# Rework of the NSA attention inner loop: engine used for probability scaling, order of the key-block groups, and position of the compressed-branch matmuls in the output accumulation

A Trainium2 kernel in Tile, reviewed for correctness before it was run.

## The reference

~~~python
import jax, jax.numpy as jnp
from jax import lax
import numpy as np
D_MODEL = 1024
BATCH = 1
SEQ = 512
DEPTH = 2
HEAD_DIM = 64
NSA_HEADS = 8
NSA_KV_GROUPS = 2
NSA_HPG = NSA_HEADS // NSA_KV_GROUPS
CMP_LEN = 32
CMP_STRIDE = 16
CMP_HIDDEN = 256
SEL_BLOCK = 64
SEL_TOPK = 16
WINDOW = 512
NSA_QBLOCK = 64
FORCE_BONUS = 1e4
GLA_HEADS = 4
GLA_DK = 32
GLA_DV = 64
GLA_RANK = 16
GLA_TAU = 16.0
GLA_CHUNK = 64
SG_GROUPS = 4
SG_CH = 64
SG_CHUNK = 128
NSA_W = NSA_HEADS * HEAD_DIM
GLA_W = GLA_HEADS * GLA_DV
SG_W = SG_GROUPS * SG_CH
D_MIX = NSA_W + GLA_W + SG_W
KV_W = NSA_KV_GROUPS * HEAD_DIM
IN_SIZES = (NSA_W, KV_W, KV_W, KV_W, KV_W, KV_W, KV_W, NSA_HEADS * 3,
            GLA_HEADS * GLA_DK, GLA_HEADS * GLA_DK, GLA_W, GLA_RANK, GLA_W, 2 * SG_W)
D_IN = sum(IN_SIZES)
D_FF = -(-8 * D_MODEL // (3 * 256)) * 256
ROPE_THETA = 10000.0
NORM_EPS = 1e-6
kernel_name = "hybrid_nsa_gla_gmlp_trunk"
def rmsnorm(x, g):
    xf = x.astype(jnp.float32)
    y = xf * lax.rsqrt(jnp.mean(xf * xf, axis=-1, keepdims=True) + NORM_EPS)
    return (y * g.astype(jnp.float32)).astype(x.dtype)
def layernorm(x, g, b):
    xf = x.astype(jnp.float32)
    mu = jnp.mean(xf, axis=-1, keepdims=True)
    var = jnp.mean(jnp.square(xf - mu), axis=-1, keepdims=True)
    y = (xf - mu) * lax.rsqrt(var + NORM_EPS)
    return (y * g.astype(jnp.float32) + b.astype(jnp.float32)).astype(x.dtype)
def rope(x, pos):
    half = x.shape[-1] // 2
    inv = 1.0 / (ROPE_THETA ** (jnp.arange(half, dtype=jnp.float32) / half))
    ang = pos[:, None] * inv[None, :]
    cos = jnp.cos(ang)[None, :, None, :]
    sin = jnp.sin(ang)[None, :, None, :]
    xf = x.astype(jnp.float32)
    x1, x2 = xf[..., :half], xf[..., half:]
    return jnp.concatenate([x1 * cos - x2 * sin, x2 * cos + x1 * sin], axis=-1).astype(x.dtype)
def masked_softmax(s, mask):
    s = jnp.where(mask, s.astype(jnp.float32), -jnp.inf)
    m = jnp.max(s, axis=-1, keepdims=True)
    m = jnp.where(jnp.isfinite(m), m, 0.0)
    e = jnp.exp(s - m)
    d = jnp.sum(e, axis=-1, keepdims=True)
    return e / jnp.where(d > 0, d, 1.0)
def compress_blocks(k_raw, pos_emb, w1, w2):
    B, S, G, hd = k_raw.shape
    nc = (S - CMP_LEN) // CMP_STRIDE + 1
    idx = np.arange(nc)[:, None] * CMP_STRIDE + np.arange(CMP_LEN)[None, :]
    blk = k_raw[:, idx] + pos_emb[None, None, :, None, :]
    blk = blk.transpose(0, 1, 3, 2, 4).reshape(B, nc, G, CMP_LEN * hd)
    return jax.nn.gelu(blk @ w1) @ w2
def importance_map(nc, nsb):
    cs = np.arange(nc) * CMP_STRIDE
    ce = cs + CMP_LEN
    bs = np.arange(nsb) * SEL_BLOCK
    be = bs + SEL_BLOCK
    ov = np.clip(np.minimum(ce[:, None], be[None, :]) - np.maximum(cs[:, None], bs[None, :]), 0, None)
    return jnp.asarray(ov / CMP_LEN, jnp.float32)
def nsa_mixer(q, k_cmp_raw, v_cmp_raw, k_slc, v_slc, k_win, v_win, gates,
              cmp_pos_k, cmp_w1_k, cmp_w2_k, cmp_pos_v, cmp_w1_v, cmp_w2_v):
    B, S, _ = q.shape
    G, HPG, hd, QB = NSA_KV_GROUPS, NSA_HPG, HEAD_DIM, NSA_QBLOCK
    pos = jnp.arange(S, dtype=jnp.float32)
    q = rope(q.reshape(B, S, NSA_HEADS, hd), pos).reshape(B, S, G, HPG, hd) * (hd ** -0.5)
    nc = (S - CMP_LEN) // CMP_STRIDE + 1
    cmp_end_np = np.arange(nc) * CMP_STRIDE + CMP_LEN - 1
    kc = compress_blocks(k_cmp_raw.reshape(B, S, G, hd), cmp_pos_k, cmp_w1_k, cmp_w2_k)
    kc = rope(kc, jnp.asarray(cmp_end_np, jnp.float32))
    vc = compress_blocks(v_cmp_raw.reshape(B, S, G, hd), cmp_pos_v, cmp_w1_v, cmp_w2_v)
    cmp_end = jnp.asarray(cmp_end_np, jnp.int32)
    nsb = S // SEL_BLOCK
    topk = min(SEL_TOPK, nsb)
    ks = rope(k_slc.reshape(B, S, G, hd), pos)
    kb = ks.reshape(B, nsb, SEL_BLOCK, G, hd).transpose(0, 3, 1, 2, 4)
    vb = v_slc.reshape(B, nsb, SEL_BLOCK, G, hd).transpose(0, 3, 1, 2, 4)
    imp_map = importance_map(nc, nsb)
    blk_id = jnp.arange(nsb)
    bi = jnp.arange(B)[:, None, None, None]
    gi = jnp.arange(G)[None, :, None, None]
    kw = jnp.pad(rope(k_win.reshape(B, S, G, hd), pos), ((0, 0), (WINDOW, 0), (0, 0), (0, 0)))
    vw = jnp.pad(v_win.reshape(B, S, G, hd), ((0, 0), (WINDOW, 0), (0, 0), (0, 0)))
    gates = jax.nn.sigmoid(gates).reshape(B, S, G, HPG, 3)
    def query_block(i):
        s0 = i * QB
        t = s0 + jnp.arange(QB)
        qb = lax.dynamic_slice_in_dim(q, s0, QB, axis=1)
        gb = lax.dynamic_slice_in_dim(gates, s0, QB, axis=1)
        s = jnp.einsum('bqghd,bcgd->bghqc', qb, kc)
        p_cmp = masked_softmax(s, (cmp_end[None, :] <= t[:, None])[None, None, None])
        o_cmp = jnp.einsum('bghqc,bcgd->bqghd', p_cmp.astype(vc.dtype), vc)
        imp = jnp.einsum('bghqc,cn->bgqn', p_cmp, imp_map)
        tb = t // SEL_BLOCK
        valid = blk_id[None, :] * SEL_BLOCK <= t[:, None]
        forced = (blk_id[None, :] == 0) | (blk_id[None, :] == tb[:, None]) | (blk_id[None, :] == tb[:, None] - 1)
        score = jnp.where(valid, imp + jnp.where(forced, FORCE_BONUS, 0.0), -jnp.inf)
        _, idx = lax.top_k(score, topk)
        ksel = kb[bi, gi, idx].reshape(B, G, QB, topk * SEL_BLOCK, hd)
        vsel = vb[bi, gi, idx].reshape(B, G, QB, topk * SEL_BLOCK, hd)
        tok = (idx[..., None] * SEL_BLOCK + jnp.arange(SEL_BLOCK)).reshape(B, G, 1, QB, topk * SEL_BLOCK)
        s = jnp.einsum('bqghd,bgqmd->bghqm', qb, ksel)
        p = masked_softmax(s, tok <= t[None, None, None, :, None])
        o_slc = jnp.einsum('bghqm,bgqmd->bqghd', p.astype(vsel.dtype), vsel)
        kwb = lax.dynamic_slice_in_dim(kw, s0, WINDOW + QB, axis=1)
        vwb = lax.dynamic_slice_in_dim(vw, s0, WINDOW + QB, axis=1)
        kpos = s0 - WINDOW + jnp.arange(WINDOW + QB)
        wmask = (kpos[None, :] <= t[:, None]) & (kpos[None, :] > t[:, None] - WINDOW) & (kpos[None, :] >= 0)
        s = jnp.einsum('bqghd,bkgd->bghqk', qb, kwb)
        p = masked_softmax(s, wmask[None, None, None])
        o_win = jnp.einsum('bghqk,bkgd->bqghd', p.astype(vwb.dtype), vwb)
        return gb[..., 0:1] * o_cmp + gb[..., 1:2] * o_slc + gb[..., 2:3] * o_win
    out = lax.map(query_block, jnp.arange(S // QB))
    return out.transpose(1, 0, 2, 3, 4, 5).reshape(B, S, NSA_W)
def gla_mixer(q, k, v, a_lr, r, w_up, b_up, norm_g):
    B, S, _ = q.shape
    H, DK, DV, C = GLA_HEADS, GLA_DK, GLA_DV, GLA_CHUNK
    f32 = jnp.float32
    q = q.reshape(B, S, H, DK).astype(f32) * (DK ** -0.5)
    k = k.reshape(B, S, H, DK).astype(f32)
    v = v.reshape(B, S, H, DV).astype(f32)
    g = jax.nn.log_sigmoid((a_lr @ w_up + b_up).astype(f32)).reshape(B, S, H, DK) / GLA_TAU
    n = S // C
    def to_chunks(a):
        return a.reshape(B, n, C, H, a.shape[-1]).transpose(1, 0, 3, 2, 4)
    causal = jnp.tril(jnp.ones((C, C), dtype=bool))
    def step(state, inp):
        qc, kc, vc, gc = inp
        bcum = jnp.cumsum(gc, axis=2)
        o_inter = jnp.einsum('bhck,bhkv->bhcv', qc * jnp.exp(bcum), state)
        diff = bcum[:, :, :, None, :] - bcum[:, :, None, :, :]
        decay = jnp.exp(jnp.where(causal[None, None, :, :, None], diff, -jnp.inf))
        attn = jnp.einsum('bhik,bhjk,bhijk->bhij', qc, kc, decay)
        o_intra = jnp.einsum('bhij,bhjv->bhiv', attn, vc)
        blast = bcum[:, :, -1:, :]
        state = jnp.exp(blast[:, :, 0, :])[..., None] * state + jnp.einsum(
            'bhjk,bhjv->bhkv', kc * jnp.exp(blast - bcum), vc)
        return state, o_inter + o_intra
    state0 = jnp.zeros((B, H, DK, DV), f32)
    _, o = lax.scan(step, state0, (to_chunks(q), to_chunks(k), to_chunks(v), to_chunks(g)))
    o = o.transpose(1, 0, 3, 2, 4).reshape(B, S, H, DV)
    o = rmsnorm(o, norm_g) * jax.nn.silu(r.astype(f32)).reshape(B, S, H, DV)
    return o.reshape(B, S, GLA_W).astype(r.dtype)
def spatial_gating(uv, ln_g, ln_b, w_s, b_s):
    B, S, _ = uv.shape
    nch = S // SG_CHUNK
    u, v = jnp.split(jax.nn.gelu(uv), 2, axis=-1)
    v = layernorm(v, ln_g, ln_b).reshape(B, nch, SG_CHUNK, SG_GROUPS, SG_CH)
    w = jnp.tril(w_s)
    s = jnp.einsum('gij,bnjgc->bnigc', w, v) + b_s.T[None, None, :, :, None]
    out = u.reshape(B, nch, SG_CHUNK, SG_GROUPS, SG_CH) * s
    return out.reshape(B, S, SG_W)
def split_columns(z):
    offs = np.cumsum(IN_SIZES)[:-1]
    return jnp.split(z, [int(o) for o in offs], axis=-1)
def setup_inputs(seed: int = 0) -> dict:
    key = jax.random.key(seed)
    ks = jax.random.split(key, 32)
    L = DEPTH
    res = (2.0 * DEPTH) ** -0.5
    def nrm(k, shape, scale):
        return jax.random.normal(k, shape, jnp.float32) * scale
    def gain(k, shape):
        return 1.0 + nrm(k, shape, 0.02)
    return {
        "x": nrm(ks[0], (BATCH, SEQ, D_MODEL), 1.0),
        "attn_norm": gain(ks[1], (L, D_MODEL)),
        "w_in": nrm(ks[2], (L, D_MODEL, D_IN), D_MODEL ** -0.5),
        "cmp_pos_k": nrm(ks[3], (L, CMP_LEN, HEAD_DIM), 0.1),
        "cmp_w1_k": nrm(ks[4], (L, CMP_LEN * HEAD_DIM, CMP_HIDDEN), (CMP_LEN * HEAD_DIM) ** -0.5),
        "cmp_w2_k": nrm(ks[5], (L, CMP_HIDDEN, HEAD_DIM), CMP_HIDDEN ** -0.5),
        "cmp_pos_v": nrm(ks[6], (L, CMP_LEN, HEAD_DIM), 0.1),
        "cmp_w1_v": nrm(ks[7], (L, CMP_LEN * HEAD_DIM, CMP_HIDDEN), (CMP_LEN * HEAD_DIM) ** -0.5),
        "cmp_w2_v": nrm(ks[8], (L, CMP_HIDDEN, HEAD_DIM), CMP_HIDDEN ** -0.5),
        "gla_w_up": nrm(ks[9], (L, GLA_RANK, GLA_HEADS * GLA_DK), GLA_RANK ** -0.5),
        "gla_b_up": nrm(ks[10], (L, GLA_HEADS * GLA_DK), 0.1),
        "gla_norm": gain(ks[11], (L, GLA_DV)),
        "sg_ln_g": gain(ks[12], (L, SG_W)),
        "sg_ln_b": nrm(ks[13], (L, SG_W), 0.02),
        "sg_w": nrm(ks[14], (L, SG_GROUPS, SG_CHUNK, SG_CHUNK), SG_CHUNK ** -0.5),
        "sg_b": 1.0 + nrm(ks[15], (L, SG_GROUPS, SG_CHUNK), 0.1),
        "w_out": nrm(ks[16], (L, D_MIX, D_MODEL), D_MIX ** -0.5 * res),
        "ffn_norm": gain(ks[17], (L, D_MODEL)),
        "w_gate": nrm(ks[18], (L, D_MODEL, D_FF), D_MODEL ** -0.5),
        "w_up": nrm(ks[19], (L, D_MODEL, D_FF), D_MODEL ** -0.5),
        "w_down": nrm(ks[20], (L, D_FF, D_MODEL), D_FF ** -0.5 * res),
        "final_norm": gain(ks[21], (D_MODEL,)),
    }
def reference(x, attn_norm, w_in, cmp_pos_k, cmp_w1_k, cmp_w2_k, cmp_pos_v, cmp_w1_v, cmp_w2_v,
              gla_w_up, gla_b_up, gla_norm, sg_ln_g, sg_ln_b, sg_w, sg_b, w_out,
              ffn_norm, w_gate, w_up, w_down, final_norm):
    for l in range(DEPTH):
        h = rmsnorm(x, attn_norm[l])
        (q, kc, vc, ksl, vsl, kwn, vwn, gts, gq, gk, gv, ga, gr, uv) = split_columns(h @ w_in[l])
        o_nsa = nsa_mixer(q, kc, vc, ksl, vsl, kwn, vwn, gts,
                          cmp_pos_k[l], cmp_w1_k[l], cmp_w2_k[l], cmp_pos_v[l], cmp_w1_v[l], cmp_w2_v[l])
        o_gla = gla_mixer(gq, gk, gv, ga, gr, gla_w_up[l], gla_b_up[l], gla_norm[l])
        o_sg = spatial_gating(uv, sg_ln_g[l], sg_ln_b[l], sg_w[l], sg_b[l])
        x = x + jnp.concatenate([o_nsa, o_gla.astype(x.dtype), o_sg], axis=-1) @ w_out[l]
        h = rmsnorm(x, ffn_norm[l])
        x = x + (jax.nn.silu(h @ w_gate[l]) * (h @ w_up[l])) @ w_down[l]
    return rmsnorm(x, final_norm)
_drawn_inputs = setup_inputs
def setup_inputs(seed=0):
    import zlib
    import numpy as np
    out = dict(_drawn_inputs(seed))
    spreads = {}
    factors = {'attn_norm': 4.717,
     'cmp_pos_k': 8.0,
     'cmp_pos_v': 12.782,
     'gla_b_up': 5.962,
     'gla_norm': 8.0,
     'sg_ln_g': 8.0,
     'sg_ln_b': 8.0,
     'ffn_norm': 4.949,
     'final_norm': 7.546}
    for name, (base, spread) in spreads.items():
        noise = np.random.default_rng([zlib.crc32(name.encode()), seed]).standard_normal(out[name].shape)
        drawn = base * np.exp(spread * noise) if base else spread * noise
        out[name] = __import__('jax').numpy.asarray(drawn.astype(out[name].dtype))
    for name, factor in factors.items():
        out[name] = (out[name] * factor).astype(out[name].dtype)
    return out
~~~

## The kernel before

This version passed the check below.

Parts that the change does not touch are left out, as marked.

~~~python
import math
from contextlib import ExitStack
import numpy as np
import concourse.bass as bass
import concourse.tile as tile
from concourse import mybir
from concourse._compat import with_exitstack
F32 = mybir.dt.float32
F32R = mybir.dt.float32r
BF16 = mybir.dt.bfloat16
I32 = mybir.dt.int32
U8 = mybir.dt.uint8
AF = mybir.ActivationFunctionType
ALU = mybir.AluOpType
AX = mybir.AxisListType
P = 128
SEQ = 512
D = 1024
L = 2
KT = D // P
NT = SEQ // P
DFF = 2816
NF = DFF // P
H = 8
G = 2
HD = 64
NC_ = 31
GH = 4
DK = 32
DV = 64
EPS = 1e-6
NEG = -1e30
WPRI = 400
WU = (5, 2, 1)
EPRI = 600
EP = {}
JS = 3
XPOOL = (1,)
WPOOL = {}
WSITE = {}
XKP = ()
SORD = (0, 1, 2, 3)
TT = "tttt"
ATAGS = "gggggggg"
OT = "o"
P0B = (3, 3, 2, 2)
PREP = {(0, 0): (("q", 0), ("q", 1)), (0, 1): (("c", 0),), (0, 3): (("d", 0),), (1, 0): (("q", 2),), (2, 0): (("q", 3),), (2, 3): (("c", 1),),
        (4, 0): (("d", 1),)}
NBOTH = 2
ISP = (3,)
ISA = (2,)
PBK = {"g": 2, "s": 3, "t": 2, "o": 1}
JG = ((0,), (1,), (2, 3))
BTAGS = "ggsssgto"
PARTS = ((0, 3), (3, 4), (7, 4))
MBIG, MHI = 2.0 ** 48, 2.0 ** 78
MDIAG = (1, 4, 5, 6)
LEVELS = (64, 32, 16, 8, 4, 2, 1)
C_Q, C_KC, C_VC, C_KS, C_GT, C_GQ, C_GV, C_GA, C_GR, C_UV = (
    0, 512, 640, 768, 1280, 1304, 1560, 1816, 1832, 2088)
def shape_constants():
    half = HD // 2
    inv = (1.0 / (np.float32(10000.0) ** (np.arange(half, dtype=np.float32) / np.float32(half)))).astype(np.float32)
    def rope_tab(pos):
        ang = (pos.astype(np.float32)[:, None] * inv[None, :]).astype(np.float32).astype(np.float64)
# ... lines 66 to 115 left out
    am[:] = np.tile(np.where(i[None, :] < 2 * r64[:, None], MHI, np.where(i[None, :] == 2 * r64[:, None], 1.0, 0.0)), (1, NT))
# ... lines 117 to 126 left out
def trunk_kernel(ctx: ExitStack, tc: tile.TileContext, a, out):
    nc = tc.nc
    sq_d = 1.0 / D
    cp = ctx.enter_context(tc.tile_pool(name="cp", bufs=1))
    wp = ctx.enter_context(tc.tile_pool(name="wp", bufs=1))
    kp = ctx.enter_context(tc.tile_pool(name="kp", bufs=1))
    sm = ctx.enter_context(tc.tile_pool(name="sm", bufs=1))
    pp = ctx.enter_context(tc.tile_pool(name="pp", bufs=1, space=bass.MemoryType.PSUM))
    uid = [0]
    def nm(s):
        uid[0] += 1
        return f"{s}_{uid[0]}"
    PB = PBK
    banks = pp.tile([P, 8, 512], F32, name="banks")
    rings = {"g": [0, 1], "t": [2, 3], "s": [4, 5, 6], "o": [7]}
    taken = {k: 0 for k in rings}
    def psum(tag):
        taken[tag] += 1
        return banks[:, rings[tag][(taken[tag] - 1) % len(rings[tag])], :]
    def small(n, tag, bufs=4, dt=F32):
        return sm.tile([P, n], dt, tag=tag, name=nm(tag), bufs=bufs)
    sm.tile([P, 32], F32, name="pad_sm")
    ident = cp.tile([P, P], F32, name="ident")
    ncf = a["cf"].shape[1]
    cf = cp.tile([P, ncf], F32, name="cf")
    o = 0
    cosb = cf[:, o : o + NT * HD].rearrange("p (t d) -> p t d", t=NT)
    o += NT * HD
    sinb = cf[:, o : o + NT * HD].rearrange("p (t d) -> p t d", t=NT)
    o += NT * HD
    cosc = cf[:, o : o + HD]
    sinc = cf[:, o + HD : o + 2 * HD]
    o += 2 * HD
    triu = cf[:, o : o + P]
    o += P
    hones = cf[:, o : o + GH]
    o += GH
# ... lines 164 to 166 left out
    mb = cp.tile([P, P + NT * 32], BF16, name="mb")
    identb = mb[:, 0:P]
    cmask = mb[:, P:].rearrange("p (t c) -> p t c", t=NT)
    m8 = cp.tile([P, 448 + P], U8, name="m8")
    cp.tile([P, 56], F32, name="pad_cp")
    def load_constants():
        nc.sync.dma_start(cf, a["cf"])
        cmr = wp.tile([P, 1024], F32, tag="raw", name="cmr", bufs=3)
        nc.sync.dma_start(cmr[:, 0 : 448 + 2 * P + NT * 32], a["cm"])
        nc.gpsimd.tensor_copy(mb, cmr[:, 448 + P : 448 + 2 * P + NT * 32])
        nc.gpsimd.tensor_copy(m8, cmr[:, 0 : 448 + P])
    lmask = m8[:, 0:448].rearrange("p (l i) -> p l i", l=7)
    eye8 = m8[:, 448:]
    raw0 = cp.tile([P, 3 * P], F32, name="vec_raw")
# ... lines 181 to 196 left out
    gat = cp.tile([P, 16], F32, name="gat")
    nc.vector.tensor_copy(gat, gps0[:, 0:16])
    warm_up(WU[1])
    vec = cp.tile([P, P], F32, name="vec")
# ... lines 201 to 221 left out
    xT = cp.tile([P, KT, SEQ], F32, name="xT")
# ... lines 223 to 247 left out
    def kt_tile():
        return kp.tile([P, 2, 2, SEQ], F32R, tag="kt", name=nm("kt"), bufs=6)
    def split_scaled(kt, kk, src, gcol):
        last_hi[:] = [nc.scalar.activation(kt[:, kk, 0, :], src, AF.Copy, scale=gcol)]
        nc.vector.scalar_tensor_tensor(kt[:, kk, 1, :], src, gcol, kt[:, kk, 0, :].bitcast(F32),
                                       op0=ALU.mult, op1=ALU.subtract)
# ... lines 254 to 260 left out
    def w_unit(n, loads, pri=WPRI, raw=None, hl=None):
        if raw is None:
            raw = wp.tile([P, 1024], F32, tag="raw", name=nm("raw"), bufs=3)
        loads(raw)
        return w_split(n, raw, pri, hl)
    def w_split(n, raw, pri=WPRI, hl=None):
        if hl is None:
            hl = wp.tile([P, 2, 1024], F32R, tag="hl", name=nm("hl"), bufs=4)
        with tc.high_priority(offset=WSITE.get(wsite[0], pri)):
            last_cast[:] = [nc.scalar.copy(hl[:, 0, 0:n], raw[:, 0:n])]
            e_ = nc.gpsimd if wsite[0] in WPOOL and wsite[1] % WPOOL[wsite[0]][1] in WPOOL[wsite[0]][0] else nc.vector
            wsite[1] += 1
            e_.tensor_tensor(hl[:, 1, 0:n], raw[:, 0:n], hl[:, 0, 0:n].bitcast(F32), op=ALU.subtract)
# ... lines 274 to 280 left out
    def w_split_rows(raw, nk, w):
        return w_split(nk * w, raw, 0)[:, :, 0 : nk * w].rearrange("p s (k c) -> p s k c", k=nk)
    def mm3(ps, lh, ll, rh, rl, start, stop, skip=False):
        nc.tensor.matmul(ps, lh, rh, start=start, stop=False, skip_group_check=skip)
        nc.tensor.matmul(ps, lh, rl, start=False, stop=False, skip_group_check=skip)
        return nc.tensor.matmul(ps, ll, rh, start=False, stop=stop, skip_group_check=skip)
    class Norm:
        def __init__(self):
            self.acc = sm.tile([P, SEQ], F32, tag="nacc", name=nm("nacc"), bufs=1)
            self.n = 0
        def add(self, src):
            if self.n == 0:
                nc.scalar.activation(self.acc, src, AF.Square)
            else:
                s = sm.tile([P, SEQ], F32, tag="nsq", name=nm("nsq"), bufs=1)
                nc.scalar.activation(s, src, AF.Square)
                nc.gpsimd.tensor_tensor(self.acc, self.acc, s, op=ALU.add)
            self.n += 1
        def finish(self, r=None, tag="t"):
# ... lines 300 to 307 left out
        def broadcast(self):
# ... lines 309 to 311 left out
            rb = sm.tile([P, SEQ], F32, tag="rb", name=nm("rb"), bufs=1)
# ... lines 313 to 325 left out
    with tc.tile_pool(name="x0", bufs=1, reuse_waits="tile") as xp:
        rs_ = []
        def big():
            return xp.tile([P, KT, P], F32, tag="xg", name=nm("xg"), bufs=2)
# ... lines 330 to 335 left out
        xs_ = [xp.tile([P, 2, D], F32, name=nm("xr")) for _ in range(2)]
        rs_.extend(xs_[t // 2][:, t % 2, :] for t in range(NT))
        def x_pair(n, c0, c1):
            return nc.sync.dma_start(xs_[n][:, :, c0:c1], a["x"][0, 2 * n * P : (2 * n + 2) * P, c0:c1].rearrange("(t p) c -> p t c", p=P))
        first = x_pair(0, 0, 256)
        er = []
        def e_load(q, k0):
            raw = xp.tile([P, D], F32, name=nm("er"))
# ... lines 344 to 349 left out
        tc.add_manual_dep(held.ins, first.ins.name, mybir.DependencyInfo(mybir.DependencyClass.Sync, mybir.DependencyReason.DATA),
                          reason="first loads alone")
        with tc.issue_after(held.ins):
            x_pair(0, 512, 1024)
            for k0 in (4, 6):
# ... lines 355 to 358 left out
        def turn(n, m0, tag):
# ... lines 360 to 367 left out
            for m in range(2):
                his[:] = [nc.scalar.activation(hls[m][0], srcs[m], AF.Copy, scale=gs[m])]
            for m in range(2):
                los[:] = [nc.vector.scalar_tensor_tensor(hls[m][1], srcs[m], gs[m], hls[m][0].bitcast(F32), op0=ALU.mult, op1=ALU.subtract)]
# ... lines 372 to 374 left out
        def weights(n):
            k0, nk, raw = er[n]
            hl = wp.tile([P, 2, 1024], F32R, tag="hl", name=nm("hl"), bufs=4)
# ... lines 378 to 383 left out
        pw = [psum("g") for _ in range(2)]
        with tc.issue_after(gtr.ins):
            keeps = [turn(0, 0, "s")]
        with tc.issue_after(his[0].ins):
            last = weights(0)
        for n in range(4):
            for p, q in ((0, 0), (1, 0), (0, 1)):
                for kk in range(2):
                    for t in range(2):
                        ins = nc.tensor.matmul(pw[t], xkt[n][:, kk, p, t * P : t * P + P], eu[n][0][:, q, kk, :],
                                               start=n == 0 and p + q + kk == 0, stop=n == 3 and q == 1 and kk == 1)
                with tc.issue_after(ins.ins):
# ... lines 396 to 416 left out
    load_vectors()
    def residual_out(m, ps, gcols, kts, nrm, late=False):
        nc.vector.tensor_tensor(xT[:, m, :], xT[:, m, :], ps, op=ALU.add)
        if nrm is not None:
# ... lines 421 to 424 left out
    class Ops:
        def __init__(self, gcols, kts, fp):
            self.g, self.kts = gcols, kts
            self.a = fp.tile([P, 4, 256], F32, tag="act", name=nm("sa"), bufs=8)
            self.s = fp.tile([P, 4, 256], F32, tag="act", name=nm("sg"), bufs=8)
            self.t = {5: kt_tile(), 6: kt_tile(), 7: fp.tile([P, 2, 2, SEQ], F32R, name=nm("op7"))}
# ... lines 431 to 467 left out
    def mixer(l, norm, xkt, eu=None):
# ... lines 469 to 494 left out
        def proj_one(t, units, width, evac):
# ... lines 496 to 500 left out
            with tc.high_priority(offset=EP.get(wsite[0], EPRI)):
                evac(t, ps)
        def proj_feat(c0, evac, apart=False, between=None):
            us = [w_rows(w_in, k0 * P, 4, c0, 256) for k0 in (0, 4)]
            ps = [psum("g") for _ in range(2)]
# ... lines 506 to 521 left out
        with tc.tile_pool(name=f"mx{l}", bufs=1, reuse_waits="tile") as mp:
            def tmp(n=SEQ, dt=F32):
                return mp.tile([P, SEQ], dt, tag="tmp", name=nm("tmp"), bufs=6)[:, 0:n]
            vst = mp.tile([P, NT, 2, G, 2, HD], F32R, name=nm("vst"))
            kcst = mp.tile([P, 2, G, 32], F32R, name=nm("kcst"))
            vcb = mp.tile([P, G, GH, 2, HD], F32R, name=nm("vcb"))
            gates = mp.tile([P, NT, 32], F32, name=nm("gates"))[:, :, 0:24]
            okt = {}
            gv = mp.tile([P, NT, 256], F32, tag="PT", name=nm("gv"), bufs=3)
            sr = mp.tile([P, NT, 256], F32, tag="PT", name=nm("sr"), bufs=3)
            wup = mp.tile([17, P], F32, name=nm("wup"))
            gn = mp.tile([P, HD], F32, name=nm("gn"))
            with tc.tile_pool(name=f"ma{l}", bufs=1, reuse_waits="tile") as ap:
                uv = ap.tile([P, NT, SEQ], F32, name=nm("uv"))
# ... lines 536 to 552 left out
                wsT = ap.tile([P, 4, P], F32, name=nm("wsT"))
                nc.vector.tensor_tensor(wsT, wps.rearrange("p (g i) -> p g i", g=4),
                                        triu.unsqueeze(1).to_broadcast([P, 4, P]), op=ALU.mult)
                lngb = ap.tile([P, 2, 256], F32, name=nm("lngb"))
# ... lines 557 to 559 left out
                rbk = ap.tile([P, 8, 32], F32, name=nm("rbk"))
# ... lines 561 to 563 left out
                kvR = [ap.tile([P, 8, 66, 2], F32R, name=nm("kvR")) for _ in range(2)]
# ... lines 565 to 607 left out
                def compress(w_i, u):
# ... lines 609 to 611 left out
                    raw = wp.tile([P, 1024], F32, tag="raw", name=nm("raw"), bufs=3)
                    nc.sync.dma_start(raw.rearrange("p (k c) -> p k c", k=4),
                                      a["cmp_w1_" + "kv"[w_i]][l][u * 512 : (u + 1) * 512, :].rearrange("(k p) c -> p k c", p=P))
                    for q in range(2):
                        hl = ap.tile([P, 2, 512], F32R, tag="w1h", name=nm("w1h"), bufs=2)
# ... lines 617 to 626 left out
                def compressed(w_i):
# ... lines 628 to 640 left out
                    w2 = ap.tile([P, 2, HD], F32, tag="w2", name=nm("w2"), bufs=2)
                    qs_.dma_start(w2, a["cmp_w2_" + nmw][l].rearrange("(k p) d -> p k d", p=P))
                    if w_i == 0:
# ... lines 644 to 651 left out
                        kcd = ap.tile([P, 2, HD], F32, name=nm("kcd"))
# ... lines 653 to 662 left out
                    else:
                        hrep = ap.tile([P, 2, G, GH, 32], F32, name=nm("hrep"))
# ... lines 665 to 734 left out
                ghl = [mp.tile([P, SEQ], F32R, tag="qr", name=nm("ghl"), bufs=4) for _ in range(2)]
                split_psum(ghl[0], ghl[1], gd)
                qkT = [mp.tile([P, SEQ], F32, tag="qr", name=nm("gqk"), bufs=4) for _ in range(2)]
# ... lines 738 to 768 left out
            kr = mp.tile([P, NT, 2 * G * HD], F32, name=nm("kr"))
            with tc.tile_pool(name=f"mg{l}", bufs=1, reuse_waits="tile") as gp:
# ... lines 771 to 783 left out
                tsel = gp.tile([P, 9 * P], F32R, name=nm("tsel"))
# ... lines 785 to 788 left out
                diag = gp.tile([P, NT, GH], F32, name=nm("diag"))
                nc.vector.tensor_copy(diag, dps[:, 0:16].rearrange("p (t h) -> p t h", t=NT))
                osb = mp.tile([P, NT, 256], F32, tag="PT", name=nm("osb"), bufs=3)
                state = gp.tile([P, DV], F32, name=nm("state"))
                ats = []
                for n in range(2):
                    ats.append(gp.tile([P, GH, P], F32, name=nm("at")))
# ... lines 796 to 798 left out
                def logits(t, groups):
                    E = Es.get(t)
                    if E is None:
                        E = Es[t] = gp.tile([P, 9, P], F32, tag="E", name=nm("E"), bufs=2)
# ... lines 803 to 809 left out
                def factors(t):
                    E = Es[t]
                    xq = xqs[t] = gp.tile([P, 7, 64], F32, tag="xq", name=nm("xq"), bufs=2)
# ... lines 813 to 824 left out
                def diagonal(t):
                    for h in range(GH):
                        nc.scalar.activation(ats[t % 2][:, h, :], ident, AF.Copy, scale=diag[:, t, h : h + 1])
                def pick(t):
                    at = ats[t % 2]
                    for lv, j, i, c, s in ((0, 0, 64, 0, 64), (1, 0, 32, 0, 32), (1, 64, 96, 32, 32)):
                        nc.scalar.copy(at[j : j + s, :, i : i + s], banks[j : j + s, 2 : 2 + GH, lv * 64 + c : lv * 64 + c + s])
                    for lv in reversed(range(2, 7)):
# ... lines 833 to 836 left out
                        mv = lmask[:, lv, :].rearrange("p (b s) -> p b s", s=s).unsqueeze(1).to_broadcast([P, GH, nb, s])
                        ins = nc.vector.copy_predicated(av, mv, ps.rearrange("p h (b s) -> p h b s", s=s))
                    return ins
                def outputs(t):
                    E, at = Es[t], ats[t % 2]
                    if t:
                        xi = tmp(P)
                        nc.vector.tensor_tensor(xi, E[:, 8, :], qkT[0][:, tks(t)], op=ALU.mult)
                        for h in range(GH):
                            r = slice(DK * h, DK * h + DK)
                            nc.tensor.matmul(banks[:, 2 + h, 0:DV], xi[r], state[r], start=True, stop=False)
                    for h in range(GH):
                        nc.tensor.matmul(banks[:, 2 + h, 0:DV], at[:, h, :], gv[:, t, h * DV : (h + 1) * DV], start=t == 0, stop=True)
                    nc.scalar.copy(osb[:, t, :].rearrange("p (h d) -> p h d", h=GH), banks[:, 2 : 2 + GH, 0:DV])
                def carry(t):
                    E = Es[t]
# ... lines 853 to 862 left out
                    else:
                        new = tmp(DV)
                        nc.scalar.copy(new, sps)
                        nc.vector.scalar_tensor_tensor(state, state, E[:, 8, 127:128], new, op0=ALU.mult, op1=ALU.add)
                with tc.issue_after(logits(0, (0, 1)).ins):
                    diagonal(0)
                factors(0)
                for t in range(NT):
# ... lines 871 to 875 left out
                    for n in range(2):
# ... lines 877 to 879 left out
                        else:
                            proj_one(c, us_b, 512, ev_b)
                        if n == 0 and t < NT - 1:
                            logits(t + 1, (2,))
                            diagonal(t + 1)
                    with tc.high_priority(offset=EPRI):
                        picked = pick(t)
                    if t < NT - 1:
                        with tc.issue_after(picked.ins):
                            factors(t + 1)
                    outputs(t)
                    if t < NT - 1:
                        carry(t)
                osq = gp.tile([P, 16, DV], F32, tag="E", name=nm("osq"), bufs=2)
# ... lines 894 to 903 left out
            with tc.tile_pool(name=f"mt{l}", bufs=1, reuse_waits="tile") as tp_:
                km2 = [tp_.tile([P, 2, SEQ], F32R, name=nm("km2")) for _ in range(G)]
                km1 = [tp_.tile([P, 2, 7, P], F32R, name=nm("km1")) for _ in range(G)]
                qm1 = [tp_.tile([P, SEQ], F32R, name=nm("qm1")) for _ in range(GH)]
                for g in range(G):
                    nc.gpsimd.dma_start(km1[g][64:128].rearrange("p b n c -> p b (n c)"), a["bm"].unsqueeze(1).to_broadcast([64, 2, 7 * P]))
                for n in range(GH):
                    nc.gpsimd.dma_start(qm1[n][64:128], a["am"])
                def prep_k(g, b):
                    kd = tmp()
# ... lines 914 to 932 left out
                def ev_q(t, ps):
                    q3 = ps.rearrange("p (h d) -> p h d", h=H)
                    rc = rq[:, t : t + 1]
                    t1 = mp.tile([P, SEQ], F32, tag="qr", name=nm("qr"), bufs=4)
                    t2 = tmp()
                    a1 = t1.rearrange("p (h d) -> p h d", h=H)
                    a2 = t2.rearrange("p (h d) -> p h d", h=H)
                    nc.vector.scalar_tensor_tensor(a1, q3, rc, cosb[:, t, :].unsqueeze(1).to_broadcast([P, H, 64]),
                                                   op0=ALU.mult, op1=ALU.mult)
                    nc.vector.scalar_tensor_tensor(a2[:, :, 0:32], q3[:, :, 32:64], rc,
                                                   sinb[:, t, 0:32].unsqueeze(1).to_broadcast([P, H, 32]),
                                                   op0=ALU.mult, op1=ALU.mult)
                    nc.vector.scalar_tensor_tensor(a2[:, :, 32:64], q3[:, :, 0:32], rc,
                                                   sinb[:, t, 32:64].unsqueeze(1).to_broadcast([P, H, 32]),
                                                   op0=ALU.mult, op1=ALU.mult)
                    (nc.vector if t == NT - 1 else nc.gpsimd).tensor_tensor(t1, t1, t2, op=ALU.add)
                    qrs.append(t1)
                site("q")
                proj_tok(units(C_Q, 512, (2, 2, 2, 2)), 512, ev_q, inside=lambda: o_transposed(osb, okt[2]))
                qst = [kp.tile([P, GH, SEQ], F32R, tag="kt", name=nm("qst"), bufs=6) for _ in range(G)]
                def prep_q(hp):
# ... lines 954 to 956 left out
                    for hh in range(2):
# ... lines 958 to 961 left out
                        nc.vector.tensor_tensor(q_[64:128], ps[hs, :], q_[0:64].bitcast(F32), op=ALU.subtract)
                pcT, pcs = {}, {}
                def prep_c(g):
                    pc = tmp()
                    pc3 = pc.rearrange("p (a c) -> p a c", c=32)
                    for i2 in range(2):
                        cs = psum("s")
                        cv = cs.rearrange("p (a s c) -> p a s c", s=2, c=32)
                        for a_ in range(8):
                            i, h4 = 2 * i2 + a_ // 4, a_ % 4
                            qs = qst[g][:, h4, i * P : (i + 1) * P]
                            nc.tensor.matmul(cv[:, a_], qs, kcst[:, :, g, :], start=a_ == 0, stop=False, skip_group_check=True)
                        for b_ in range(2):
                            nc.tensor.matmul(cv[:, 4 * b_ : 4 * b_ + 4, 0, :], identb,
                                             cmask[:, 2 * i2 + b_, :].unsqueeze(1).to_broadcast([P, 4, 32]),
                                             start=False, stop=b_ == 1, skip_group_check=True)
                        pv = pc3[:, 8 * i2 : 8 * i2 + 8, :]
                        nc.scalar.copy(pv, cv[:, :, 0, :])
# ... lines 980 to 988 left out
                    nc.vector.reciprocal(cd, cd)
                    gvw = gates.rearrange("p t (h b) -> p t h b", b=3)[:, :, g * GH : (g + 1) * GH, 0]
                    nc.vector.tensor_tensor(cd.rearrange("p (t h) -> p t h", t=NT), cd.rearrange("p (t h) -> p t h", t=NT),
                                            gvw, op=ALU.mult)
                    nc.vector.tensor_tensor(pc3, pc3, cd.unsqueeze(2).to_broadcast([P, 16, 32]), op=ALU.mult)
                    pcs[g] = pc
                def prep_d(g):
# ... lines 996 to 998 left out
                    if g == 0:
                        pt = tp_.tile([P, 2, SEQ], F32R, name=nm("pcT"))
                        pt = [pt[:, 0, :], pt[:, 1, :]]
                    else:
                        pt = [mp.tile([P, SEQ], F32R, tag="qr", name=nm("pcT"), bufs=4) for _ in range(2)]
                    split_psum(pt[0], pt[1], ps)
                    pcT[g] = pt
                def prep(h, at):
                    for f, i in PREP.get((h, at), ()):
                        if f == "q":
                            prep_q(i)
                        elif f == "c":
                            prep_c(i)
                        else:
                            prep_d(i)
                def load_q(h):
                    (nc.gpsimd.tensor_copy if h > 1 else nc.scalar.copy)(qm1[h % GH][0:64], qst[h // GH][0:64, h % GH, :])
                for hp in range(H // 2):
                    if hp % 2 == 0:
# ... lines 1018 to 1020 left out
                    for hh in range(2):
                        h = 2 * hp + hh
                        g, h4 = h // GH, h % GH
                        prep(h, 0)
                        qa = qm1[h % GH]
# ... lines 1026 to 1028 left out
                        O = psum(OT[h % len(OT)])
                        first = True
                        for br in range(2):
                            if br == 1:
                                prep(h, 2)
                            if br == 0:
                                dens = [small(NT, "den", 4) for _ in range(2)]
                                both = []
                                for i in range(NBOTH):
                                    n = P * (i + 1)
                                    S = psum("s")
                                    S3 = S[:, 0 : 2 * n].rearrange("p (b k) -> p b k", b=2)
                                    tk = slice(i * P, (i + 1) * P)
                                    kd = km1[g][:, :, 0:2, :] if i else km1[g][:, :, 6, :]
                                    nc.tensor.matmul(S3, qst[g][:, h4, tk], km2[g][:, :, 0:n], start=True, stop=False)
                                    nc.tensor.matmul(S3, qa[:, tk], kd, start=False, stop=True)
                                    nmx = small(2, "nmx", 8)
                                    nc.vector.tensor_reduce(nmx, S3, axis=AX.X, op=ALU.max, negate=True)
                                    pb = []
                                    for b_ in range(2):
                                        p_ = tp_.tile([P, n], F32, tag=f"P{i}", name=nm("P"), bufs=P0B[i])
# ... lines 1050 to 1052 left out
                                    both.append(pb)
                            den = dens[br]
                            ps_ = [pb[br] for pb in both]
                            for i in range(NBOTH, NT):
                                n = P * (i + 1)
                                S = psum("s")
                                tk = slice(i * P, (i + 1) * P)
                                kd = km1[g][:, br, 0:6, :]
                                kd = kd.rearrange("p (n s) c -> p n s c", s=2)[:, :, 0, :] if i == 2 else kd.rearrange("p (o x) c -> p o x c", o=2)[:, :, 0:3:2, :]
                                nc.tensor.matmul(S[:, 0:n], qst[g][:, h4, tk], km2[g][:, br, 0:n], start=True, stop=False)
                                nc.tensor.matmul(S[:, 0:n], qa[:, tk], kd, start=False, stop=True)
                                nmx = small(1, "nmx", 8)
                                nc.vector.tensor_reduce(nmx, S[:, 0:n], axis=AX.X, op=ALU.max, negate=True)
                                p_ = tp_.tile([P, n], F32, tag=f"P{i}", name=nm("P"), bufs=P0B[i])
                                nc.scalar.activation(p_, S[:, 0:n], AF.Exp, bias=nmx, accum_out=den[:, i : i + 1])
                                ps_.append(p_)
                            if br == 0:
                                prep(h, 1)
                            rc, rr = small(NT, "rc", 4), small(NT, "rr", 4)
                            nc.vector.reciprocal(rc, den)
                            nc.vector.tensor_tensor(rr[:, 0:3], rc[:, 0:3], gates[:, 0:3, 3 * h + 1 + br], op=ALU.mult)
                            scaled = None
                            for i in SORD:
                                if i in ISP:
                                    p3 = nc.gpsimd.tensor_scalar(ps_[i], ps_[i], rc[:, i : i + 1], gates[:, i, 3 * h + 1 + br : 3 * h + 2 + br], op0=ALU.mult, op1=ALU.mult)
                                elif i in ISA:
                                    nc.scalar.activation(ps_[i], ps_[i], AF.Copy, scale=rr[:, i : i + 1])
                                else:
                                    scaled = nc.vector.tensor_scalar(ps_[i], ps_[i], rr[:, i : i + 1], None, op0=ALU.mult)
                            tc.add_manual_dep(p3.ins, scaled.ins.name, mybir.DependencyInfo(mybir.DependencyClass.Sync, mybir.DependencyReason.DATA),
                                              reason="port")
                            for js in JG:
                                T = psum(TT[js[0]])
                                c = 0
                                for j in js:
                                    for i in range(j, NT):
                                        nc.tensor.transpose(T[:, c : c + P], ps_[i][:, j * P : (j + 1) * P], ident)
                                        c += P
                                if js[0] < JS:
                                    pt = mp.tile([P, 2, c], F32R, tag="PT", name=nm("PT"), bufs=3)
                                    split_psum(pt[:, 0, :], pt[:, 1, :], T[:, 0:c])
                                else:
                                    pf = mp.tile([P, c], F32, tag="PT", name=nm("PT"), bufs=3)
                                    nc.scalar.copy(pf, T[:, 0:c])
                                c = 0
                                for j in js:
                                    n = SEQ - j * P
                                    lhs = vst[:, j, br, g].rearrange("p s d -> p (s d)")
                                    if js[0] < JS:
                                        nc.tensor.matmul(O[:, j * P : SEQ], lhs, pt[:, 0, c : c + n], start=first, stop=False)
                                        nc.tensor.matmul(O[:, j * P : SEQ], lhs, pt[:, 1, c : c + n], start=False, stop=False)
                                    else:
                                        nc.tensor.matmul(O[:, j * P : SEQ], lhs.bitcast(F32), pf[:, c : c + n],
                                                         start=False, stop=False)
                                    first = False
                                    c += n
                        prep(h, 3)
                        lhs = vcb[:, g, h4].rearrange("p s d -> p (s d)")
                        hs = slice(64 * hh, 64 * hh + 64)
                        ls = slice(64 - 64 * hh, 128 - 64 * hh)
                        nc.tensor.matmul(O, lhs, pcT[g][0], start=False, stop=False)
                        nc.tensor.matmul(O, lhs, pcT[g][1], start=False, stop=True)
                        nc.scalar.copy(oc[hs, :], O[ls, :])
                        nc.vector.tensor_tensor(oc[hs, :], oc[hs, :], O[hs, :], op=ALU.add)
                    split_psum(kt[:, hp % 2, 0, :], kt[:, hp % 2, 1, :], oc)
            return okt
    def out_proj(l, okt, k0, kts, nrm, tags=None):
        tags = tags or ATAGS
        site("o%d" % k0)
        for mq in range(KT // 2):
            u = w_rows(a["w_out"][l], k0 * P, 4, mq * 256, 256)
            for b in range(2):
                ps = psum(tags[2 * mq + b])
                for kk in range(4):
                    o_ = okt[(k0 + kk) // 2]
                    mm3(ps, u[:, 0, kk, b * P : (b + 1) * P], u[:, 1, kk, b * P : (b + 1) * P],
                        o_[:, kk % 2, 0, :], o_[:, kk % 2, 1, :], kk == 0, kk == 3)
                residual_out(2 * mq + b, ps, g_ffn(l), kts, nrm, mq > 1)
        if nrm is not None:
            with tc.issue_after(last_hi[0].ins):
                for m in range(4, KT):
                    nrm.add(xT[:, m, :])
# ... lines 1135 to 1161 left out
    def finish(l, fp, xt, fl, acts, after):
        nk = len(acts)
        gf = fp.tile([P, D], F32, tag="act", name="gf", bufs=8)
        nc.scalar.dma_start(gf, a["final_norm"].rearrange("(o d) -> o d", o=1).to_broadcast([P, D]))
        us = []
        for k in range(nk):
            hl = kt_tile().rearrange("p a b c -> p a (b c)") if k < 2 else None
            raw = fp.tile([P, 1024], F32, tag="wy", name=nm("wy"), bufs=2) if k < 2 else None
            if k < 2:
                with tc.issue_after(after.ins):
                    us.append(w_rows(a["w_down"][l], fl[k] * P, 1, 0, D, 0, raw, hl)[:, :, 0, :])
            else:
                us.append(w_rows(a["w_down"][l], fl[k] * P, 1, 0, D, 0, raw, hl)[:, :, 0, :])
        for t in range(NT):
# ... lines 1176 to 1188 left out
            ygt = [fp.tile([P, SEQ], F32, tag="ft", name=nm("yg"), bufs=6) for _ in range(2)]
            ys = ygt
            for h, (c0, c1) in enumerate(cuts):
# ... lines 1192 to 1194 left out
                sq = fp.tile([P, SEQ], F32, tag="ft", name=nm("fsq"), bufs=6)
                nc.scalar.activation(sq[:, 0 : c1 - c0], y, AF.Square, accum_out=ss[:, h : h + 1])
                yg = ygt[c0 // 512][:, c0 % 512 : c0 % 512 + c1 - c0]
                (nc.vector if t == NT - 1 else nc.gpsimd).tensor_tensor(yg, y, gf[:, c], op=ALU.mult)
                if h < nh - 1:
                    nc.vector.tensor_scalar(pre, ss[:, 0:1], -0.5 * sq_d, -0.5 * EPS, op0=ALU.mult, op1=ALU.add) if h == 0 else \
# ... lines 1201 to 1204 left out
            rsqrt1(r, v)
            nc.scalar.activation(xt[:, t, 0:512], ys[0], AF.Copy, scale=r)
            nc.sync.dma_start(out[0, tk, 0:512], xt[:, t, 0:512])
            nc.vector.tensor_scalar(xt[:, t, 512:D], ys[1], r, None, op0=ALU.mult)
            nc.scalar.dma_start(out[0, tk, 512:D], xt[:, t, 512:D])
    def ffn(l, fp, norm, kts, ops, kts_next, nrm_next, g_next):
        site("ffn")
        HF = DFF // 2
        def t_():
            return fp.tile([P, SEQ], F32, tag="ft", name=nm("ft"), bufs=6)
        hp_, hn_, cc = small(NT, "rh", 2), small(NT, "rq", 2), small(NT, "cc", 2)
        zb0 = fp.tile([P, KT, SEQ], F32, name=nm("zb"))
# ... lines 1217 to 1224 left out
        def plain_block(fl):
            acts, rb = [], None
            steps = [5, 6, 7, 0]
            def through(pss):
                gx, th, ux = t_(), t_(), t_()
                nc.vector.tensor_tensor(gx, pss[0], rb, op=ALU.mult)
                nc.scalar.activation(th, gx, AF.Tanh, scale=0.5)
                nc.vector.scalar_tensor_tensor(ux, pss[1], 0.5, rb, op0=ALU.mult, op1=ALU.mult)
                nc.vector.tensor_tensor(ux, ux, gx, op=ALU.mult)
                nc.vector.scalar_tensor_tensor(ux, th, 1.0, ux, op0=ALU.add, op1=ALU.mult)
                act = fp.tile([P, 2, SEQ], F32R, tag="act", name=nm("act"), bufs=8)
                split_psum(act[:, 0, :], act[:, 1, :], ux)
                acts.append(act)
            for n, f in enumerate(fl):
# ... lines 1239 to 1246 left out
                for bk in ks:
# ... lines 1248 to 1252 left out
                    x_ = kts[k // 2]
                    ins = mm3(pss[b], us[b][:, 0, k, :], us[b][:, 1, k, :], x_[:, k % 2, 0, :], x_[:, k % 2, 1, :], k == 0, k == KT - 1)
                if n:
                    through(pss)
                else:
                    held = [pss]
                if n and steps:
                    ops.need(steps.pop(0))
            return acts
        def quads(mat, c0, w, copy, use, pri=WPRI):
# ... lines 1263 to 1268 left out
            def raw_(tag, bufs):
                if tag == "raw":
                    return wp.tile([P, 1024], F32, tag="raw", name=nm("raw"), bufs=3)
                return fp.tile([P, 1024], F32, tag=tag, name=nm(tag), bufs=bufs)
# ... lines 1273 to 1281 left out
            def summed(k0, half, k1, half1, tag):
                raws, us = [], []
                for u in range(2):
                    raw = raw_(tag, 2)
                    load(raw, k0, half, u)
                    load(raw, k1, half1, u, nc.gpsimd)
                    raws.append(raw)
                    us.append(view(w_split(2 * w, raw, pri)))
                return raws, us
            def product(i, us, ps, start, stop):
                for tt in range(2):
                    tk = slice(tt * P, (tt + 1) * P)
                    for kt in range(4):
                        u = us[kt // 2][:, :, kt % 2, :]
                        mm3(ps[tt][:, 0:w], ops.at(i, kt, 0)[:, tk], ops.at(i, kt, 1)[:, tk], u[:, 0], u[:, 1],
                            start and kt == 0, stop and kt == 3, True)
            A = [psum("g") for _ in range(2)]
            product(1, plain(0, 0), A, True, True)
            yield
            B = [psum("s") for _ in range(2)]
# ... lines 1302 to 1307 left out
            C = [psum(x) for x in "so"]
# ... lines 1309 to 1312 left out
            for u in range(2):
# ... lines 1314 to 1318 left out
                us.append(view(w_split(2 * w, X[u], pri)))
            product(6, us, A, False, True)
            with tc.high_priority(offset=EPRI):
                c12 = [copy(tt, 1, A[tt][:, 0:w]) for tt in range(2)]
            yield
            _, us = summed(0, 1, 4, 1, "raw")
            product(7, us, A, False, True)
            with tc.high_priority(offset=EPRI):
                for tt in range(2):
                    use(2 + tt, 1, copy(2 + tt, 1, A[tt][:, 0:w]), C[tt][:, 0:w])
            yield
            us = [view(w_split(2 * w, Y[u], pri)) for u in range(2)]
            product(3, us, C, False, True)
            with tc.high_priority(offset=EPRI):
                for tt in range(2):
# ... lines 1334 to 1336 left out
            for u in range(2):
# ... lines 1338 to 1341 left out
                us.append(view(w_split(2 * w, X[u], pri)))
            product(4, us, A, False, True)
            with tc.high_priority(offset=EPRI):
                for tt in range(2):
# ... lines 1346 to 1373 left out
        def turned(n, half):
            f0, nb = parts[n]
            res = []
            for b in range(nb):
# ... lines 1378 to 1380 left out
                act = fp.tile([P, 2, SEQ], F32R, tag="act", name=nm("act"), bufs=8)
                split_psum(act[:, 0, :], act[:, 1, :], ps)
                res.append(act)
            return res
        def down_m(fl, acts, m, nb, w, last=True, early=False):
            def loads(raw):
                for half in range(2):
# ... lines 1388 to 1443 left out
    for l in range(L):
        okt = mixer(l, norm, xkt, eu if l == 0 else None)
        fnorm = Norm()
        with tc.tile_pool(name=f"ff{l}", bufs=1, reuse_waits="tile") as fp:
# ... lines 1448 to 1457 left out
_INS = ['x', 'attn_norm', 'w_in', 'cmp_pos_k', 'cmp_w1_k', 'cmp_w2_k', 'cmp_pos_v', 'cmp_w1_v', 'cmp_w2_v',
        'gla_w_up', 'gla_b_up', 'gla_norm', 'sg_ln_g', 'sg_ln_b', 'sg_w', 'sg_b', 'w_out',
        'ffn_norm', 'w_gate', 'w_up', 'w_down', 'final_norm']
def kernel(**inputs):
# ... lines 1462 to 1468 left out
    for name, arr in srcs.items():
        arrays[f"in_{name}_dram"] = arr
        aps[name] = nc.dram_tensor(f"in_{name}_dram", arr.shape, mybir.dt.from_np(arr.dtype), kind="ExternalInput").ap()
    out = nc.dram_tensor("out_0_dram", (1, SEQ, D), F32, kind="ExternalOutput").ap()
# ... lines 1473 to 1477 left out
~~~

## The change

The softmax scaling of all four query tiles moves to GpSimd as one two-scalar multiply (`rc` times gate). This frees VectorE and ScalarE and removes the `rr` product and the manual port dependency. Tiles are scaled from the largest down, and key-block groups are walked in reverse, so the transposes of tiles 2 and 3 can start before tiles 0 and 1 are scaled. For every head but the first, the compressed-branch matmuls, whose operands are ready early, now open the accumulation in `O`, and the last key-block matmul closes it. A pad in the `sm` pool grows to make up for the dropped `rr` slots.

~~~diff
--- before.py
+++ after.py
@@ -38,17 +38,17 @@
 XPOOL = (1,)
 WPOOL = {}
 WSITE = {}
 XKP = ()
-SORD = (0, 1, 2, 3)
+SORD = (3, 2, 1, 0)
 TT = "tttt"
 ATAGS = "gggggggg"
 OT = "o"
 P0B = (3, 3, 2, 2)
 PREP = {(0, 0): (("q", 0), ("q", 1)), (0, 1): (("c", 0),), (0, 3): (("d", 0),), (1, 0): (("q", 2),), (2, 0): (("q", 3),), (2, 3): (("c", 1),),
         (4, 0): (("d", 1),)}
 NBOTH = 2
-ISP = (3,)
+ISP = (3, 2, 1, 0)
 ISA = (2,)
 PBK = {"g": 2, "s": 3, "t": 2, "o": 1}
 JG = ((0,), (1,), (2, 3))
 BTAGS = "ggsssgto"
@@ -144,9 +144,9 @@
         taken[tag] += 1
         return banks[:, rings[tag][(taken[tag] - 1) % len(rings[tag])], :]
     def small(n, tag, bufs=4, dt=F32):
         return sm.tile([P, n], dt, tag=tag, name=nm(tag), bufs=bufs)
-    sm.tile([P, 32], F32, name="pad_sm")
+    sm.tile([P, 64], F32, name="pad_sm")
     ident = cp.tile([P, P], F32, name="ident")
     ncf = a["cf"].shape[1]
     cf = cp.tile([P, ncf], F32, name="cf")
     o = 0
@@ -1067,22 +1067,14 @@
                                 nc.scalar.activation(p_, S[:, 0:n], AF.Exp, bias=nmx, accum_out=den[:, i : i + 1])
                                 ps_.append(p_)
                             if br == 0:
                                 prep(h, 1)
-                            rc, rr = small(NT, "rc", 4), small(NT, "rr", 4)
+                            rc = small(NT, "rc", 4)
                             nc.vector.reciprocal(rc, den)
-                            nc.vector.tensor_tensor(rr[:, 0:3], rc[:, 0:3], gates[:, 0:3, 3 * h + 1 + br], op=ALU.mult)
-                            scaled = None
                             for i in SORD:
-                                if i in ISP:
-                                    p3 = nc.gpsimd.tensor_scalar(ps_[i], ps_[i], rc[:, i : i + 1], gates[:, i, 3 * h + 1 + br : 3 * h + 2 + br], op0=ALU.mult, op1=ALU.mult)
-                                elif i in ISA:
-                                    nc.scalar.activation(ps_[i], ps_[i], AF.Copy, scale=rr[:, i : i + 1])
-                                else:
-                                    scaled = nc.vector.tensor_scalar(ps_[i], ps_[i], rr[:, i : i + 1], None, op0=ALU.mult)
-                            tc.add_manual_dep(p3.ins, scaled.ins.name, mybir.DependencyInfo(mybir.DependencyClass.Sync, mybir.DependencyReason.DATA),
-                                              reason="port")
-                            for js in JG:
+                                nc.gpsimd.tensor_scalar(ps_[i], ps_[i], rc[:, i : i + 1], gates[:, i, 3 * h + 1 + br : 3 * h + 2 + br], op0=ALU.mult, op1=ALU.mult)
+                            lhc = vcb[:, g, h4].rearrange("p s d -> p (s d)")
+                            for js in (JG if h == 0 and br == 0 else JG[::-1]):
                                 T = psum(TT[js[0]])
                                 c = 0
                                 for j in js:
                                     for i in range(j, NT):
@@ -1093,26 +1085,30 @@
                                     split_psum(pt[:, 0, :], pt[:, 1, :], T[:, 0:c])
                                 else:
                                     pf = mp.tile([P, c], F32, tag="PT", name=nm("PT"), bufs=3)
                                     nc.scalar.copy(pf, T[:, 0:c])
+                                if first and h > 0:
+                                    nc.tensor.matmul(O, lhc, pcT[g][0], start=True, stop=False)
+                                    nc.tensor.matmul(O, lhc, pcT[g][1], start=False, stop=False)
+                                    first = False
                                 c = 0
                                 for j in js:
                                     n = SEQ - j * P
                                     lhs = vst[:, j, br, g].rearrange("p s d -> p (s d)")
                                     if js[0] < JS:
                                         nc.tensor.matmul(O[:, j * P : SEQ], lhs, pt[:, 0, c : c + n], start=first, stop=False)
-                                        nc.tensor.matmul(O[:, j * P : SEQ], lhs, pt[:, 1, c : c + n], start=False, stop=False)
+                                        nc.tensor.matmul(O[:, j * P : SEQ], lhs, pt[:, 1, c : c + n], start=False, stop=h > 0 and br == 1 and j == 0)
                                     else:
                                         nc.tensor.matmul(O[:, j * P : SEQ], lhs.bitcast(F32), pf[:, c : c + n],
                                                          start=False, stop=False)
                                     first = False
                                     c += n
                         prep(h, 3)
-                        lhs = vcb[:, g, h4].rearrange("p s d -> p (s d)")
                         hs = slice(64 * hh, 64 * hh + 64)
                         ls = slice(64 - 64 * hh, 128 - 64 * hh)
-                        nc.tensor.matmul(O, lhs, pcT[g][0], start=False, stop=False)
-                        nc.tensor.matmul(O, lhs, pcT[g][1], start=False, stop=True)
+                        if h == 0:
+                            nc.tensor.matmul(O, lhc, pcT[g][0], start=False, stop=False)
+                            nc.tensor.matmul(O, lhc, pcT[g][1], start=False, stop=True)
                         nc.scalar.copy(oc[hs, :], O[ls, :])
                         nc.vector.tensor_tensor(oc[hs, :], oc[hs, :], O[hs, :], op=ALU.add)
                     split_psum(kt[:, hp % 2, 0, :], kt[:, hp % 2, 1, :], oc)
             return okt
~~~

## The check

The check is the build for the chip, then a run in the instruction-level simulator with its race detector on. The run must end, and the outputs must be finite and agree with the reference within bounds. The ways it can end:

A. it passes
B. a data race: two accesses to the same memory (SBUF, PSUM or DRAM) that nothing orders, a PSUM bank conflict among them
C. a semaphore race: a wait that different increments can meet, or an increment or clear that is not ordered with a wait and can change what the wait sees
D. deadlock or hang: instructions wait on each other for ever, whether the build finds the cycle, the simulator stops, or the run times out
E. NaN or inf turns up in an output or on the way
F. wrong values: finite, but they differ from the reference by more than the check allows
G. a read of memory that was never written or still holds another tile's data, or an access out of bounds
H. the build refuses the kernel: no space, an operand or instruction that the hardware rules do not allow, or a check of the builder such as low-precision accumulation
I. the chip stops the program with an error

## The review, before the run

**Accumulation in `O` (bank 7).** This is the riskiest part, because the reversed groups no longer begin with a full-width matmul.

- Heads 1 to 7: the first group is now `(2, 3)`, whose outputs cover only `O[:, 256:512]` and `O[:, 384:512]`. Before them the code issues `nc.tensor.matmul(O, lhc, pcT[g][0], start=True, stop=False)`. It writes all 512 columns on 128 partitions, so every `has_written` bit it needs is set. `first = False` follows, so no later matmul clears the bits.
- The last matmul for these heads is branch 1, group `(0,)`, second half. It writes `O[:, 0:SEQ]` and carries `stop=h > 0 and br == 1 and j == 0`. That closes the whole bank exactly once.
- Head 0, branch 0 keeps `JG` forward, so `j=0` opens with `start=True` over 512 columns. Branch 1 is reversed with `start=False` throughout. The guarded `if h == 0` pair then adds the compressed term and stops.
- Each head adds the compressed pair exactly once: at the front for `h > 0`, at the end for `h == 0`.
- All groups have `js[0]` of 0, 1 or 2, below `JS = 3`, so the `pf` path, which has no stop, is never taken.

**Is `pcT[g]` ready?** `PREP` runs `("d", 0)` at `(0, 3)`, before head 0's closing pair and before head 1. It runs `("d", 1)` at `(4, 0)`, and `prep(h, 0)` stands at the top of head 4. `prep_c(1)` at `(2, 3)` precedes that. So the moved read always follows the write in code order, and Tile orders the engines. The g=1 `pcT` tiles sit in tag `qr` with the same last head as before.

**Bank reuse between heads.** Head h+1's opening matmul overwrites the bank that `nc.scalar.copy(oc[hs, :], O[ls, :])` and the following vector add read. It is a tracked write after read on `banks`. No visible prep claims the `o` ring mid-head, and the prep points are unchanged.

**Slots and deadlock.** In reverse order `ps_[2]` and `ps_[3]` are read first, and all four tiles are held until group `(0,)`.

- P0 and P1 need two live tiles per head (both branches) against `P0B` of 3.
- P2 and P3 need one per branch against 2.
- In code order all of a head's probability tiles are finished before the next head writes any, so sequential order always fits.
- `PT` still takes one tile per group with 3 slots, each released by its own `O` matmuls. `T` still rotates through banks 2 and 3, three times per branch.

**Scaling.** `nc.gpsimd.tensor_scalar(ps_[i], ps_[i], rc[:, i : i + 1], gates[...])` is the form already used for tile 3. The operands are SBUF fp32 with two `[P, 1]` fp32 scalars, and nothing is in PSUM. `den` columns 0 and 1 come from the `both` pass and 2 and 3 from the loop, so `reciprocal(rc, den)` reads only written data. Exp, reciprocal, in-place scale and transpose form a chain of true dependencies. The removed `add_manual_dep` only kept VectorE and GpSimd off the shared port. The Trainium skill's SBUF page describes that contention as blocking, not corruption.

**Space.** `rr` was 4 slots of 16 bytes. If each is padded to 32 bytes, they make 128 bytes per partition, and the pad grows by 32 fp32, also 128 bytes. The pool would stay the same size unless unseen code still uses tag `rr`.

**Indices.** Group `(2, 3)` packs blocks `(2,2)`, `(2,3)`, `(3,3)` into 384 columns. The consumer advances `c` by 256 and then 128, matching the transposes.

**Numerics.** `(p*rc)*gate` replaces `p*(rc*gate)` on tiles 0 to 2, and the fp32 sum order changes. Both are rounding-level. With 8 blocks and top-k 8 there is no selection to flip.

**Least trusted place.** The `first`/`stop` bookkeeping on `O` deserves the least trust, because head 0 and the other heads now open and close the bank differently. Traced through both cases, it holds. What remains is hidden lines that might still name `p3`, `scaled` or `rr`.

Chances: A 0.90, B 0.01, C 0.01, D 0.03, E 0.01, F 0.02, G 0.01, H 0.01, I 0.00.

Forecast: A

## The result

The version passed the check. It also gave the right result on a Trainium2 chip.

## Which parts matter

Each of these was run through the same check:

- the change without its part at lines 42 to 42 (from `SORD = (0, 1, 2, 3)`) of the kernel before: passed the check
- the change without its part at lines 1103 to 1114 (from `nc.tensor.matmul(O[:, j * P : SEQ], lhs, pt[:, 1, c : c + n], start=Fa`) of the kernel before: gave wrong values ("output 0 (1, 512, 1024): relative error 1.827e-01 (under 2e-2 is asked for); farthest at (0, 181, 247): 8.065046310424805 for -0.450478196144104")

## Why

The bookkeeping on `O` decides this change. `O` comes from `OT = "o"`, whose ring is the single bank 7, so all eight heads accumulate in that bank one after another.

**One compressed term per head.** For `h > 0` the pair sits behind `if first and h > 0:`. `first` is `True` only before a head's first group, so the pair is emitted once, in branch 0. The old closing pair is now under `if h == 0:`. Eight heads therefore give eight pairs.

The run with lines 1103 to 1114 put back shows what this depends on. That part restores the unconditional closing pair and leaves the new opening pair in place, so by the code heads 1 to 7 add `lhc` times `pcT[g]` twice. The run gave wrong values, with a relative error of 1.827e-01 against the 2e-2 asked for. The same part also puts back `stop=False` on the key-block matmul. The run does not separate the two edits, but a doubled term explains a finite wrong sum. The Trainium skill's PSUM page says the last-matmul flag has no observable effect on the chip.

**Opening and closing the bank.** For `h > 0` the opener `nc.tensor.matmul(O, lhc, pcT[g][0], start=True, stop=False)` covers all 512 columns. `first = False` then keeps the key-block matmuls from clearing the bits again. Had that line been left out, the next matmul would have carried `start=True` again. Its output is only columns 256 to 511, but the clear covers the whole bank. On the chip, by the PSUM page's rules, the compressed partial sum would then have been overwritten, in those columns by that matmul and in the others by later ones (not run). The close is `stop=h > 0 and br == 1 and j == 0`. With `JG[::-1]`, block 0 comes last in branch 1, so the stop falls on that head's final write.

**Why head 0 differs.** `pcT` starts as an empty dict and `pcT[0]` is filled by `prep_d(0)` at `prep(0, 3)`, after both branches of head 0. Using the opener there would look up a missing key while the kernel is built (not run). For group 1, `("d", 1)` stands at `(4, 0)` and runs before head 4's opener. Head 0's branch 0 also keeps `JG` forward, so it opens with the full-width block 0.

**Bank reuse between heads.** In code order, head h's `nc.scalar.copy(oc[hs, :], O[ls, :])` and the vector add after it come first. Head h+1's opener comes later and waits for them. On bank 7 those reads wait for matmuls of head h, which come before them in the code, so this reuse makes no cycle.

**Scaling.** Each tile is written (tiles 2 and 3 by the printed `Exp`; the write of tiles 0 and 1 is in omitted lines), scaled in place by `nc.gpsimd.tensor_scalar`, then read by `nc.tensor.transpose`. These are true dependencies on one tile, and Tile orders them. The dropped manual edge, marked `"port"`, protected no data. VectorE and GpSimd share an SBUF port pair that the Trainium skill's SBUF page describes as an exclusive lock: the loser blocks.

`SORD` only sets the order in which four independent tiles are scaled. The run with the old order passed, so correctness does not rest on it.

**Not settled.** No run isolates the larger `pad_sm`, the moved scaling or the reversed group order. Whether the pad was needed for space is open, and so is any gain in speed.

## On a chip

A simulator pass leaves open how the chip's own PSUM bits, engine timing and shared SBUF port behave under the new order; here the result states that a Trainium2 run also gave the right output. That rests on the result alone, with no chip log shown. Whether the change is faster on the chip rests on nothing shown.

## The review in hindsight

The forecast was right. The deciding step was the count "Each head adds the compressed pair exactly once: at the front for `h > 0`, at the end for `h == 0`." The run with the closing part put back breaks that count and fails on values. The review also placed its least trust in the `first`/`stop` bookkeeping on `O`, the one area where a run with a part left out failed.

The check that `pcT[g]` is filled in code order before the moved read closed the other serious suspicion. It explains why head 0 needs its own path.

On the chip, by the PSUM page's rules, one argument is stronger than the sum needs. The review treats the narrow first group as dangerous and rests safety on the opener writing all 512 columns. By the PSUM rules a `start=True` matmul clears the bits of the whole bank in the 32-partition quadrants it writes, and later matmuls overwrite where a bit is clear. An opener with fewer columns that still writes all 128 partitions would therefore still sum correctly by those rules (not run here). Of the `first` flag and the moved pair, the sum needs one start per head, placed first, and one compressed pair per head. The review checked both, so the forecast does not suffer.

## What to carry to other kernels

When a term of a PSUM accumulation moves from the end of a group to its front, count its matmuls per loop trip on every path, the special first trip included: leaving the old copy in place gave finite wrong values here. Where the group has its bank to itself, check also that its first matmul, and no later one, starts it, and that this matmul writes every 32-partition quadrant the group uses, because a start clears the bits of the whole bank in the quadrants it writes. Confirm that the moved operand is written before its new place in code order. Here both orders of the independent in-place scalings passed the check.
